# Residual staging ahead of the first layer norm (feature-major Z rows) and the engine used for the feature rounding copy

A Trainium2 kernel in Tile, reviewed for correctness before it was run.

## The reference

~~~python
import math
import jax, jax.numpy as jnp
from jax import lax
import numpy as np
D_MODEL = 1024
BATCH = 1
SEQ = 1024
DEPTH = 1
DEC_BATCH = 8
DEC_SEQ = 1
PAST_LEN = 8192
PAGE_SIZE = 128
N_M_HEADS = 4
M_HEAD_DIM = D_MODEL // N_M_HEADS
M_WIDTH = N_M_HEADS * M_HEAD_DIM
CHUNK = 64
POOL_WINDOWS = (2, 4, 8, 16)
N_POOL_GROUPS = len(POOL_WINDOWS)
POOL_GROUP_DIM = D_MODEL // N_POOL_GROUPS
POOL_WIDTH = N_POOL_GROUPS * POOL_GROUP_DIM
POOL_BUF = max(POOL_WINDOWS) - 1
N_MEM = 256
N_X_HEADS = 4
X_HEAD_DIM = D_MODEL // N_X_HEADS
X_WIDTH = N_X_HEADS * X_HEAD_DIM
D_FF = ((8 * D_MODEL // 3 + 127) // 128) * 128
CONV_WIDTH = 3
N_BRANCH = 3
ALPHA = (2.0 * DEPTH) ** 0.25
BETA = (8.0 * DEPTH) ** -0.25
LN_EPS = 1e-5
NEG = -1e30
IN_SPLITS = (M_WIDTH, M_WIDTH, M_WIDTH, M_WIDTH, N_M_HEADS, N_M_HEADS, POOL_WIDTH, X_WIDTH, N_BRANCH * D_MODEL)
IN_WIDTH = sum(IN_SPLITS)
IN_OFFSETS = tuple(int(v) for v in np.cumsum(IN_SPLITS)[:-1])
F_GATE_OFF = 4 * M_WIDTH + N_M_HEADS
kernel_name = "hybrid_mlstm_pool_memxattn_step"
def layer_norm(x, g, b):
    xf = x.astype(jnp.float32)
    mu = jnp.mean(xf, axis=-1, keepdims=True)
    var = jnp.mean(jnp.square(xf - mu), axis=-1, keepdims=True)
    return ((xf - mu) * lax.rsqrt(var + LN_EPS) * g.astype(jnp.float32) + b.astype(jnp.float32)).astype(x.dtype)
def mlstm_chunkwise(q, k, v, ig, lf, C0, n0, m0):
    B, L, H, Dk = q.shape
    f32 = jnp.float32
    Lc = min(CHUNK, L)
    nc = -(-L // Lc)
    pad = nc * Lc - L
    q = q.astype(f32)
    k = k.astype(f32) * (Dk ** -0.5)
    v = v.astype(f32)
    ig = ig.astype(f32)
    lf = lf.astype(f32)
    if pad:
        p4 = ((0, 0), (0, pad), (0, 0), (0, 0))
        p3 = ((0, 0), (0, pad), (0, 0))
        q, k, v = jnp.pad(q, p4), jnp.pad(k, p4), jnp.pad(v, p4)
        ig = jnp.pad(ig, p3, constant_values=NEG)
        lf = jnp.pad(lf, p3)
    def to_chunks(t):
        return jnp.moveaxis(t.reshape((B, nc, Lc) + t.shape[2:]), 1, 0)
    causal = jnp.tril(jnp.ones((Lc, Lc), dtype=bool))[None, :, :, None]
    def step(carry, inp):
        C, n, m = carry
        qc, kc, vc, ic, fc = inp
        b = jnp.cumsum(fc, axis=1)
        a = ic - b
        mt = b + jnp.maximum(m[:, None, :], lax.cummax(a, axis=1))
        inter = jnp.exp(m[:, None, :] + b - mt)
        logd = a[:, None, :, :] + b[:, :, None, :] - mt[:, :, None, :]
        dmat = jnp.exp(jnp.where(causal, logd, NEG))
        s = jnp.einsum('bthd,bshd->btsh', qc, kc) * dmat
        num = jnp.einsum('btsh,bshd->bthd', s, vc) + inter[..., None] * jnp.einsum('bthd,bhde->bthe', qc, C)
        den = jnp.sum(s, axis=2) + inter * jnp.einsum('bthd,bhd->bth', qc, n)
        h = num / jnp.maximum(jnp.abs(den), jnp.exp(-mt))[..., None]
        mL = mt[:, -1]
        bL = b[:, -1]
        ws = jnp.exp(a + bL[:, None] - mL[:, None])
        decay = jnp.exp(m + bL - mL)
        kw = kc * ws[..., None]
        C_new = decay[..., None, None] * C + jnp.einsum('bshd,bshe->bhde', kw, vc)
        n_new = decay[..., None] * n + jnp.sum(kw, axis=1)
        return (C_new, n_new, mL), h
    (C, n, m), h = lax.scan(step, (C0.astype(f32), n0.astype(f32), m0.astype(f32)),
                            tuple(to_chunks(t) for t in (q, k, v, ig, lf)))
    h = jnp.moveaxis(h, 0, 1).reshape(B, nc * Lc, H, Dk)[:, :L]
    return h, C, n, m
def pool_mix(u, buf, pos0, w_pool, pool_scale):
    B, L, _ = u.shape
    P = POOL_BUF
    ext = jnp.concatenate([buf.astype(u.dtype), u], axis=1)
    extf = ext.astype(jnp.float32)
    cs = jnp.concatenate([jnp.zeros((B, 1, POOL_WIDTH), jnp.float32), jnp.cumsum(extf, axis=1)], axis=1)
    pos = pos0 + jnp.arange(L, dtype=jnp.int32)
    outs = []
    for g, w in enumerate(POOL_WINDOWS):
        lo, hi = g * POOL_GROUP_DIM, (g + 1) * POOL_GROUP_DIM
        wsum = cs[:, P + 1:P + 1 + L, lo:hi] - cs[:, P + 1 - w:P + 1 - w + L, lo:hi]
        cnt = jnp.minimum(w, pos + 1).astype(jnp.float32)[None, :, None]
        outs.append(wsum / cnt - extf[:, P:, lo:hi])
    d = jnp.stack(outs, axis=2).astype(u.dtype)
    y = jnp.einsum('blgc,gce->blge', d, w_pool).reshape(B, L, POOL_WIDTH) * pool_scale
    return y, ext[:, -P:]
def mem_kv(mem, w_kv):
    B = mem.shape[0]
    kv = (mem @ w_kv).reshape(B, N_MEM, 2, N_X_HEADS, X_HEAD_DIM)
    return kv[:, :, 0], kv[:, :, 1]
def mem_xattn(xq, mk, mv, w_x_out):
    B, L, _ = xq.shape
    q = xq.reshape(B, L, N_X_HEADS, X_HEAD_DIM).astype(jnp.float32)
    s = jnp.einsum('blhd,bmhd->bhlm', q, mk.astype(jnp.float32)) * (X_HEAD_DIM ** -0.5)
    p = jax.nn.softmax(s, axis=-1)
    o = jnp.einsum('bhlm,bmhd->blhd', p, mv.astype(jnp.float32)).astype(xq.dtype)
    return o.reshape(B, L, X_WIDTH) @ w_x_out
def conv_ffn(x, buf, w_up, conv_w, conv_b, w_down):
    L = x.shape[1]
    hup = x @ w_up
    ext = jnp.concatenate([buf.astype(hup.dtype), hup], axis=1)
    c = ext[:, 0:L] * conv_w[0] + ext[:, 1:L + 1] * conv_w[1] + ext[:, 2:L + 2] * conv_w[2] + conv_b
    a, b = jnp.split(c, 2, axis=-1)
    return (jax.nn.gelu(a) * b) @ w_down, ext[:, -(CONV_WIDTH - 1):]
def trunk_layer(x, mk, mv, C0, n0, m0, pbuf, cbuf, pos0,
                w_in, b_in, mh_g, w_m_out, w_pool, pool_scale, w_x_out, w_o,
                ln1_g, ln1_b, w_up, conv_w, conv_b, w_down, ln2_g, ln2_b):
    B, L, _ = x.shape
    proj = x @ w_in + b_in
    q, k, v, o, ig, fg, u, xq, gates = jnp.split(proj, IN_OFFSETS, axis=-1)
    hs = lambda t: t.reshape(B, L, N_M_HEADS, M_HEAD_DIM)
    lf = jax.nn.log_sigmoid(fg.astype(jnp.float32))
    ht, C, n, m = mlstm_chunkwise(hs(q), hs(k), hs(v), ig, lf, C0, n0, m0)
    hc = jax.nn.sigmoid(hs(o).astype(jnp.float32)) * ht
    mu = jnp.mean(hc, axis=-1, keepdims=True)
    var = jnp.mean(jnp.square(hc - mu), axis=-1, keepdims=True)
    hn = (hc - mu) * lax.rsqrt(var + LN_EPS) * mh_g.reshape(N_M_HEADS, M_HEAD_DIM).astype(jnp.float32)
    y_m = hn.reshape(B, L, M_WIDTH).astype(x.dtype) @ w_m_out
    y_p, pbuf_new = pool_mix(u, pbuf, pos0, w_pool, pool_scale)
    y_x = mem_xattn(xq, mk, mv, w_x_out)
    g = jax.nn.sigmoid(gates.reshape(B, L, N_BRANCH, D_MODEL))
    mix = (g[:, :, 0] * y_m + g[:, :, 1] * y_p + g[:, :, 2] * y_x) @ w_o
    x = layer_norm(ALPHA * x + mix, ln1_g, ln1_b)
    f, cbuf_new = conv_ffn(x, cbuf, w_up, conv_w, conv_b, w_down)
    x = layer_norm(ALPHA * x + f, ln2_g, ln2_b)
    return (x, C.astype(C0.dtype), n.astype(n0.dtype), m.astype(m0.dtype),
            pbuf_new.astype(pbuf.dtype), cbuf_new.astype(cbuf.dtype))
def setup_inputs(seed: int = 0) -> dict:
    key = jax.random.key(seed)
    ks = iter(jax.random.split(key, 40))
    def nrm(shape, scale):
        return scale * jax.random.normal(next(ks), shape, jnp.float32)
    d = {}
    d['x_prompt'] = nrm((BATCH, SEQ, D_MODEL), 1.0)
    d['mem_prompt'] = nrm((BATCH, N_MEM, D_MODEL), 1.0)
    d['x_sample'] = nrm((DEC_BATCH, DEC_SEQ, D_MODEL), 1.0)
    d['cache_mem_k'] = nrm((DEPTH, DEC_BATCH, N_MEM, N_X_HEADS, X_HEAD_DIM), 1.0)
    d['cache_mem_v'] = nrm((DEPTH, DEC_BATCH, N_MEM, N_X_HEADS, X_HEAD_DIM), 1.0)
    d['state_C'] = nrm((DEPTH, DEC_BATCH, N_M_HEADS, M_HEAD_DIM, M_HEAD_DIM), 1.0)
    d['state_n'] = nrm((DEPTH, DEC_BATCH, N_M_HEADS, M_HEAD_DIM), 1.0)
    d['state_m'] = nrm((DEPTH, DEC_BATCH, N_M_HEADS), 1.0)
    d['state_pool'] = nrm((DEPTH, DEC_BATCH, POOL_BUF, POOL_WIDTH), 1.0)
    d['state_conv'] = nrm((DEPTH, DEC_BATCH, CONV_WIDTH - 1, 2 * D_FF), 1.0)
    d['ln_in_g'] = 1.0 + nrm((D_MODEL,), 0.02)
    d['ln_in_b'] = nrm((D_MODEL,), 0.02)
    d['w_in'] = nrm((DEPTH, D_MODEL, IN_WIDTH), D_MODEL ** -0.5)
    b_in = nrm((DEPTH, IN_WIDTH), 0.02)
    d['b_in'] = b_in.at[:, F_GATE_OFF:F_GATE_OFF + N_M_HEADS].add(jnp.linspace(3.0, 6.0, N_M_HEADS))
    d['mh_g'] = 1.0 + nrm((DEPTH, M_WIDTH), 0.02)
    d['w_m_out'] = nrm((DEPTH, M_WIDTH, D_MODEL), M_WIDTH ** -0.5)
    d['w_pool'] = nrm((DEPTH, N_POOL_GROUPS, POOL_GROUP_DIM, POOL_GROUP_DIM), POOL_GROUP_DIM ** -0.5)
    d['pool_scale'] = 1.0 + nrm((DEPTH, POOL_WIDTH), 0.02)
    d['w_mem_kv'] = nrm((DEPTH, D_MODEL, 2 * X_WIDTH), D_MODEL ** -0.5)
    d['w_x_out'] = nrm((DEPTH, X_WIDTH, D_MODEL), X_WIDTH ** -0.5)
    d['w_o'] = nrm((DEPTH, D_MODEL, D_MODEL), BETA * D_MODEL ** -0.5)
    d['ln1_g'] = 1.0 + nrm((DEPTH, D_MODEL), 0.02)
    d['ln1_b'] = nrm((DEPTH, D_MODEL), 0.02)
    d['w_up'] = nrm((DEPTH, D_MODEL, 2 * D_FF), D_MODEL ** -0.5)
    d['conv_w'] = nrm((DEPTH, CONV_WIDTH, 2 * D_FF), CONV_WIDTH ** -0.5)
    d['conv_b'] = nrm((DEPTH, 2 * D_FF), 0.02)
    d['w_down'] = nrm((DEPTH, D_FF, D_MODEL), BETA * D_FF ** -0.5)
    d['ln2_g'] = 1.0 + nrm((DEPTH, D_MODEL), 0.02)
    d['ln2_b'] = nrm((DEPTH, D_MODEL), 0.02)
    return d
def reference(x_prompt, mem_prompt, x_sample, cache_mem_k, cache_mem_v, state_C, state_n, state_m,
              state_pool, state_conv, ln_in_g, ln_in_b, w_in, b_in, mh_g, w_m_out, w_pool, pool_scale,
              w_mem_kv, w_x_out, w_o, ln1_g, ln1_b, w_up, conv_w, conv_b, w_down, ln2_g, ln2_b):
    dt = x_prompt.dtype
    xp = layer_norm(x_prompt, ln_in_g, ln_in_b)
    xs = layer_norm(x_sample, ln_in_g, ln_in_b)
    pC, pn, pm, ppool, pconv, pmk, pmv = [], [], [], [], [], [], []
    sC, sn, sm, spool, sconv = [], [], [], [], []
    for l in range(DEPTH):
        w = (w_in[l], b_in[l], mh_g[l], w_m_out[l], w_pool[l], pool_scale[l], w_x_out[l], w_o[l],
             ln1_g[l], ln1_b[l], w_up[l], conv_w[l], conv_b[l], w_down[l], ln2_g[l], ln2_b[l])
        mk, mv = mem_kv(mem_prompt, w_mem_kv[l])
        xp, C1, n1, m1, pb1, cb1 = trunk_layer(
            xp, mk, mv,
            jnp.zeros((BATCH, N_M_HEADS, M_HEAD_DIM, M_HEAD_DIM), dt),
            jnp.zeros((BATCH, N_M_HEADS, M_HEAD_DIM), dt),
            jnp.zeros((BATCH, N_M_HEADS), dt),
            jnp.zeros((BATCH, POOL_BUF, POOL_WIDTH), dt),
            jnp.zeros((BATCH, CONV_WIDTH - 1, 2 * D_FF), dt),
            0, *w)
        pC.append(C1); pn.append(n1); pm.append(m1); ppool.append(pb1); pconv.append(cb1)
        pmk.append(mk); pmv.append(mv)
        xs, C2, n2, m2, pb2, cb2 = trunk_layer(
            xs, cache_mem_k[l], cache_mem_v[l], state_C[l], state_n[l], state_m[l],
            state_pool[l], state_conv[l], PAST_LEN, *w)
        sC.append(C2); sn.append(n2); sm.append(m2); spool.append(pb2); sconv.append(cb2)
    return (xp, xs,
            jnp.stack(pC), jnp.stack(pn), jnp.stack(pm), jnp.stack(ppool), jnp.stack(pconv),
            jnp.stack(pmk), jnp.stack(pmv),
            jnp.stack(sC), jnp.stack(sn), jnp.stack(sm), jnp.stack(spool), jnp.stack(sconv))
_first_inputs = setup_inputs
def setup_inputs(seed=0):
    import zlib
    import numpy as np
    out = dict(_first_inputs(seed))
    spreads = {}
    factors = {'cache_mem_k': 2.745,
     'mh_g': 8.0,
     'pool_scale': 8.0,
     'ln1_b': 2.706,
     'conv_b': 6.21,
     'ln2_g': 3.122,
     'ln2_b': 2.739}
    for name, (base, spread) in spreads.items():
        noise = np.random.default_rng([zlib.crc32(name.encode()), seed]).standard_normal(out[name].shape)
        drawn = base * np.exp(spread * noise) if base else spread * noise
        out[name] = __import__('jax').numpy.asarray(drawn.astype(out[name].dtype))
    for name, factor in factors.items():
        out[name] = (out[name] * factor).astype(out[name].dtype)
    return out
_narrow_inputs = setup_inputs
def setup_inputs(seed=0):
    out = dict(_narrow_inputs(seed))
    wider = {'mh_g': 4.34, 'pool_scale': 4.98, 'ln2_g': 3.52, 'ln2_b': 3.51}
    for name, times in wider.items():
        mean = out[name].mean()
        out[name] = (mean + times * (out[name] - mean)).astype(out[name].dtype)
    return out
_drawn_inputs = setup_inputs
def setup_inputs(seed=0):
    import zlib
    import numpy as np
    out = dict(_drawn_inputs(seed))
    spreads = {}
    factors = {}
    for name, (base, spread) in spreads.items():
        noise = np.random.default_rng([zlib.crc32(name.encode()), seed]).standard_normal(out[name].shape)
        drawn = base * np.exp(spread * noise) if base else spread * noise
        out[name] = __import__('jax').numpy.asarray(drawn.astype(out[name].dtype))
    for name, factor in factors.items():
        out[name] = (out[name] * factor).astype(out[name].dtype)
    return out
~~~

## The kernel before

This version passed the check below.

Parts that the change does not touch are left out, as marked.

~~~python
from contextlib import ExitStack
import concourse.bass as bass
import concourse.tile as tile
from concourse import mybir
from concourse.masks import make_identity
from concourse._compat import with_exitstack
F32 = mybir.dt.float32
F32R = mybir.dt.float32r
AF = mybir.ActivationFunctionType
OP = mybir.AluOpType
AX = mybir.AxisListType
D = 1024
T = 1024
NS = 8
TT = T + NS
ALPHA = 2.0 ** 0.25
EPS = 1e-5
FF = 2816
NFF = FF // 128
OFF_G, OFF_U, OFF_XQ, OFF_GATE = 4096, 4104, 5128, 6152
PASSES = (((640, 392), (8, 5, 6, 7)), ((256, 384), (2, 3, 4)), ((0, 256), (0, 1)))
CHUNKS = ((0, 384), (384, 384), (768, 264))
NH = 21
NW = 3
NEG = -1e30
EARLY = 4
PARTS = 2
SHARE = 0.1
AGE = 2.0
GRAIN = 0.6
class Side:
    def __init__(self, lanes):
        self.lanes = [[] for _ in range(lanes)]
        self.credit = [0.0] * lanes
        self.done = set()
    def add(self, lane, name, gen):
        self.lanes[lane].append((name, gen))
    def step(self, i):
# ... lines 39 to 80 left out
def tile_hybrid_step(ctx: ExitStack, tc: tile.TileContext, x_prompt, mem_prompt, x_sample, cache_mem_k,
# ... lines 82 to 88 left out
    cp = ctx.enter_context(tc.tile_pool(name="consts", bufs=1))
    xp = ctx.enter_context(tc.tile_pool(name="xT", bufs=1))
    wp = ctx.enter_context(tc.tile_pool(name="weights", bufs=2))
    hp = ctx.enter_context(tc.tile_pool(name="rows", bufs=NH))
    pp = ctx.enter_context(tc.tile_pool(name="psum", bufs=1, space=bass.MemoryType.PSUM))
    dp = ctx.enter_context(tc.tile_pool(name="scratch", bufs=1, space=bass.MemoryType.DRAM))
    uid = [0]
    def nm(s):
        uid[0] += 1
        return f"{s}_{uid[0]}"
    def H(s, dt=F32):
        return hp.tile([128, TT], dt, tag="h", name=nm(s))
    def PS(s="ps"):
        return pp.tile([128, 512], F32, tag="s", bufs=5, name=nm(s))
    def DR(s, shape):
        return dp.tile(shape, F32, tag=nm(s), name=nm(s))
    def raw_f(t):
        return t.bitcast(F32)
    side = Side(2)
    ident = cp.tile([128, 128], F32, name="ident")
    make_identity(nc, ident)
    cmask = cp.tile([128, 128], F32, name="cmask")
    nc.gpsimd.memset(cmask, 0.0)
    nc.gpsimd.affine_select(out=cmask, in_=cmask, pattern=[[1, 128]], compare_op=OP.is_ge, fill=NEG,
                            base=0, channel_multiplier=-1)
    warm = cp.tile([128, 1], F32, name="warm")
    nc.scalar.activation(warm, ident[:, 0:1], AF.Copy)
    wz = cp.tile([128, 128], mybir.dt.bfloat16, name="wz")
    nc.vector.memset(wz, 0.0)
# ... lines 118 to 120 left out
    xhi = xp.tile([128, 8, TT], F32R, name="xhi")
    xlo = xp.tile([128, 8, TT], F32R, name="xlo")
    units = []
    def weight_tile(s, tag, bufs, dt):
        t = wp.tile([128, 1024], dt, tag=tag, bufs=bufs, name=nm(tag)) if s.tile is None else s.tile(dt)
        return t[:, :s.nk * s.w].rearrange("p (k c) -> p k c", k=s.nk)
    def load(s):
        t = H("raw")[:, :1024] if s.early else wp.tile([128, 1024], F32, tag="raw", bufs=2, name=nm("raw"))
        s.raw = t[:, :s.nk * s.w].rearrange("p (k c) -> p k c", k=s.nk)
        nc.sync.dma_start(s.raw, s.src)
    def split_part(s, k):
# ... lines 132 to 135 left out
        ks = slice(k * n, (k + 1) * n)
        nc.scalar.activation(s.hi[:, ks], s.raw[:, ks], AF.Copy)
        (nc.gpsimd if s.pool else nc.vector).tensor_sub(s.lo[:, ks], s.raw[:, ks], raw_f(s.hi[:, ks]))
    def run_units(first_loads):
        order, last_use = [], {}
        for i, u in enumerate(units):
            if isinstance(u.split, Split):
                if u.split not in order:
                    order.append(u.split)
                last_use[u.split] = i
# ... lines 146 to 148 left out
        def load_more(first=0):
            while len(here) < len(order):
                n = len(here)
                s = order[n]
                if n < first or n < min(split + 2, free + NW + 1) or s.early and n < split + EARLY:
                    load(s)
                    here[n] = clock
                else:
                    break
        def tick(us, force=False):
            nonlocal split, part, clock, last
            clock += us
            if split not in here or not (split < free + NW or order[split].tile):
                return
            if not force and (clock - last < space or clock - here[split] < AGE):
                return
            last = clock
# ... lines 166 to 172 left out
        for i, u in enumerate(units):
# ... lines 174 to 180 left out
            tick(0.0)
            if i + 2 < len(units) and units[i + 2].ahead:
                units[i + 2].ahead()
            for c0, n in u.chunks:
                ci = CHUNKS.index((c0, n)) if (c0, n) in CHUNKS else 0
                if u.need:
                    u.need(ci)
                dense += 1
                wide = u.wide and dense % 2
                p = PS("pd") if wide else pp.tile([128, 512], F32, tag="d", bufs=3, name=nm("pd"))
                seq = []
                for k in range(u.nk):
                    xh, xl = u.mov(k, c0, n)
                    wh = u.split.hi[:, k, u.col:u.col + u.m]
                    seq += [(wh, xh), (wh, xl)]
                    if u.split.lo is not None:
                        seq.append((u.split.lo[:, k, u.col:u.col + u.m], xh))
                us = 0.0
                for j, (a, b) in enumerate(seq):
                    nc.tensor.matmul(p[:u.m, :n], lhsT=a, rhs=b, start=j == 0, stop=j == len(seq) - 1)
                    us += u.ratio * max(n, 256) / 2400.0
                    if us >= GRAIN and len(seq) - j > 3:
                        tick(us)
                        side.advance(us)
                        us = 0.0
                post[:] = [g for g in post if next(g, g) is not g]
                g = u.evac(ci, c0, n, p)
                if g:
# ... lines 209 to 227 left out
    def mov_x(k, c0, n):
        return xhi[:, k, c0:c0 + n], xlo[:, k, c0:c0 + n]
    w_in2 = w_in[0]
    rowsA = hp.tile([128, 128], F32, tag="h", name="rowsA")
    rowsB = hp.tile([128, 128], F32, tag="h", name="rowsB")
    rowsC = hp.tile([128, 128], F32, tag="h", name="rowsC")
# ... lines 234 to 239 left out
    def load_x(i):
        xt[i] = H(f"x{i}")
        if i < 8:
            nc.sync.dma_start(xt[i][:, :D], x_prompt[0, i * 128:(i + 1) * 128, :])
        else:
            nc.sync.dma_start(xt[i][:NS, :D], x_sample[:, 0, :])
    def load_rows():
        for dst, src, n in ((0, b_in[0, :4096], 32), (32, b_in[0, OFF_U:], 40), (72, mh_g[0], 8),
# ... lines 248 to 258 left out
    bg = cp.tile([64, 1], F32, name="bg")
    wg = cp.tile([128, 8, 8], F32, name="wg")
    m0 = cp.tile([4, NS], F32, name="m0")
    colA = cp.tile([128, 120], F32, name="colA")
    colB = cp.tile([128, 176], F32, name="colB")
    kbias = cp.tile([128, 8], F32, name="kbias")
    def bias_in(f):
        return colA[:, f:f + 1]
    U0, XQ0, GT0, MH, PSC, LIG, LIB, L1G, L1B = 32, 40, 48, 72, 80, 88, 96, 104, 112
    def make_cols():
        p = PS()
        nc.tensor.transpose(p[:, :120], rowsA[:120], ident[:120, :120])
        nc.vector.tensor_copy(colA, p[:, :120])
        nc.vector.tensor_scalar_mul(kbias, colA[:, 8:16], 1.0 / 16.0)
    def make_conv_cols():
        p = PS()
        nc.tensor.transpose(p[:, :88], rowsB[:88], ident[:88, :88])
        nc.tensor.transpose(p[:, 88:176], rowsC[:88], ident[:88, :88])
        nc.vector.tensor_copy(colB, p[:, :176])
    sp = ctx.enter_context(tc.tile_pool(name="small", bufs=4))
    half = cp.tile([128, 1], F32, name="half")
    nc.vector.memset(half, -0.5)
    def ln_stats(parts, n):
        st = sp.tile([128, 2, 6], F32, name=nm("st"), tag="st")
        for i, p in enumerate(parts):
            nc.vector.bn_stats(st[:n, i, :], p)
        return mean_dev(st, len(parts), n)
    def mean_dev(st, parts, n):
        mv = sp.tile([128, 2], F32, name=nm("mv"), tag="mv")
        nc.vector.bn_aggr(mv[:n], st[:n, :parts, :])
        rs = sp.tile([128, 1], F32, name=nm("rs"), tag="rs")
        nc.vector.tensor_scalar_add(rs[:n], mv[:n, 1:2], EPS)
        nc.gpsimd.tensor_tensor(out=rs[:n], in0=rs[:n], in1=half[:n], op=OP.pow)
        return mv, rs
    def normalise(out, src, mv, rs, n):
        nc.vector.tensor_scalar(out, src, mv[:n, 0:1], rs[:n], op0=OP.subtract, op1=OP.mult)
    def minus_mean(mv, rs, n):
        nb = sp.tile([128, 1], F32, name=nm("nb"), tag="nb")
        nc.vector.scalar_tensor_tensor(nb[:n], mv[:n, 0:1], -1.0, rs[:n], op0=OP.mult, op1=OP.mult)
        return nb
    def to_features(rows, c0, n, g0, b0, wait, per=1):
        for f in range(8):
            p = PS()
            for j, (t, m) in enumerate(rows):
                nc.tensor.transpose(p[:, j * 128:j * 128 + m], t[:m, f * 128:(f + 1) * 128], ident[:m, :m])
            tmp = cur[0].tile([128, 392], F32, tag="tmp", bufs=3, name=nm("tmp"))
            nc.scalar.activation(tmp[:, :n], p[:, :n], AF.Identity, bias=colA[:, b0 + f:b0 + f + 1],
                                 scale=colA[:, g0 + f:g0 + f + 1])
            nc.vector.tensor_copy(xhi[:, f, c0:c0 + n], tmp[:, :n])
            nc.vector.tensor_sub(xlo[:, f, c0:c0 + n], tmp[:, :n], raw_f(xhi[:, f, c0:c0 + n]))
            if f % per == per - 1:
                yield wait * per
    def rows_of(t):
        return 128 if t < 8 else NS
    def g_rows_in():
        st = {}
        for i in range(10):
            if i < 9:
                m = rows_of(i)
                st[i] = ln_stats([xt[i][:m, :512], xt[i][:m, 512:D]], m)
            if i:
                m = rows_of(i - 1)
                normalise(xt[i - 1][:m, :D], xt[i - 1][:m, :D], *st[i - 1], m)
                ready.append(i - 1)
            yield 2.8
    def g_ln_in():
        for c, (c0, n) in enumerate(CHUNKS):
            tiles = (3 * c, 3 * c + 1, 3 * c + 2)
            while tiles[-1] not in ready:
                yield 1.0
            yield 2.0
            yield from to_features([(xt.pop(i), rows_of(i)) for i in tiles], c0, n, LIG, LIB, 1.0)
            ready.append(f"in{c}")
    ready = []
    def wait_for(what):
        while what not in ready:
            side.advance(0.5)
    ph = ExitStack()
    cur = [ph.enter_context(tc.tile_pool(name="phase0", bufs=2))]
    def next_phase(name):
        flush()
        ph.close()
        cur[0] = ph.enter_context(tc.tile_pool(name=name, bufs=2))
    def GX(s, bufs=4):
        return cur[0].tile([128, TT], F32, tag="gx", bufs=bufs, name=nm(s))
    def K1(p=128, w=256, dt=F32):
        return cur[0].tile([128, 258], dt, tag="k1", bufs=9, name=nm("k1"))[:p, :w]
    memT = [[H(f"memT{i}{p}", F32R)[:, :1024].rearrange("p (k c) -> p k c", k=4) for i in range(2)]
            for p in "hl"]
    def mem_transposes():
        for k in range(8):
            p = PS()
            for i in range(2):
                nc.tensor.transpose(p[:, i * 128:(i + 1) * 128], memr[i][:, k * 128:(k + 1) * 128], ident)
            a, b = memT[0][k // 4][:, k % 4, :], memT[1][k // 4][:, k % 4, :]
            nc.scalar.activation(a, p[:, :256], AF.Copy)
            nc.vector.tensor_sub(b, p[:, :256], raw_f(a))
    def mov_mem(k, c0, n):
        return memT[0][k // 4][:, k % 4, c0:c0 + n], memT[1][k // 4][:, k % 4, c0:c0 + n]
# ... lines 358 to 360 left out
    def kv_unit(j, split, col):
        f = j % 8
        def evac(ci, c0, n, p):
            if j % 4 == 0:
                kvH[j // 4] = H("kvT")
            t = kvT[j] = kvH[j // 4][:, (j % 4) * 256:(j % 4 + 1) * 256]
            nc.scalar.activation(t, p[:, :256], AF.Copy)
        return Unit(split, col, 8, mov_mem, evac, chunks=((0, 256),))
    def g_kv_rows():
        for w in range(2):
            rows = [H("kvr") for _ in range(2)]
            for f in range(8):
                q = PS()
                t = kvT[8 * w + f]
                for i in range(2):
                    nc.tensor.transpose(q[:, i * 128:(i + 1) * 128], t[:, i * 128:(i + 1) * 128], ident)
                for i in range(2):
                    nc.vector.tensor_copy(rows[i][:, f * 128:(f + 1) * 128], q[:, i * 128:(i + 1) * 128])
                if not w:
                    nc.sync.dma_start(ktD[f // 2][:, f % 2, :], t)
                yield 2.0
# ... lines 382 to 388 left out
    for j, (s, c) in enumerate(weight_pairs(w_mem_kv[0], 0, 2048)):
        u = kv_unit(j, s, c)
        s.pool = j > 1
        s.early = True
        if j == 0:
# ... lines 394 to 398 left out
        if j == 1:
            def second():
                load_x(1)
                load_x(2)
                side.add(0, "rows_in", g_rows_in())
            u.before = second
        if j == 3:
            u.before = lambda: (make_cols(), side.add(1, "ln_in", g_ln_in()))
        if 4 <= j <= 9:
            u.before = lambda i=j - 1: load_x(i)
# ... lines 409 to 413 left out
    RT = cp.tile([128, 8, 4, 4], F32, name="RT")
    dec = cp.tile([128, 4, 8], F32, name="dec")
    decS = cp.tile([128, 32], F32, name="decS")
    wsS = cp.tile([128, 32], F32, name="wsS")
    scol = cp.tile([32, 3], F32, name="scol")
    sD = DR("sD", [3, 32])
    smpT = cp.tile([128, 4, 2, 32], F32, name="smpT")
# ... lines 421 to 424 left out
    def gate_prepare():
        w = H("gatew", F32R)[:, :800].rearrange("p (k c) -> p k c", k=8)
        GateSplit.hi = w
        nc.vector.memset(raw_f(w), 0.0)
        for i, o in ((0, 0), (4, 32)):
            nc.vector.tensor_copy(w[:, :, o:o + 4], wg[:, :, i:i + 4])
            nc.vector.tensor_sub(w[:, :, 64 + o:68 + o], wg[:, :, i:i + 4], raw_f(w[:, :, o:o + 4]))
        gate_rows["i"], gate_rows["f"] = H("gi"), H("gf")
    def gate_evac(ci, c0, n, p):
# ... lines 434 to 438 left out
        if ci == 2:
            side.add(0, "gates", g_gates())
    def g_gates():
        gi, gf = gate_rows["i"][0:4], gate_rows["f"][0:4]
        e, u, t = H("ge")[0:4], H("gu")[0:4], H("gt")[0:4]
        R = H("R")
# ... lines 445 to 462 left out
        b, mt = u, t
        nc.vector.tensor_tensor_scan(b[:, :T], e[:, :T], lf[:, :T], 0.0, op0=OP.mult, op1=OP.add)
        nc.vector.tensor_tensor_scan(mt[:, :T], lf[:, :T], gi[:, :T], 0.0, op0=OP.add, op1=OP.max)
        yield 6.0
        nc.vector.tensor_copy(b[:, T:], lf[:, T:])
# ... lines 468 to 497 left out
        for c in range(8):
            if c % 4 == 0:
                p = PS()
            nc.tensor.transpose(p[:, (c % 4) * 128:(c % 4 + 1) * 128], R[:, c * 128:(c + 1) * 128], ident)
            if c % 4 == 3:
                pv = p.rearrange("p (c q x) -> p c q x", c=4, q=4)
# ... lines 504 to 506 left out
        for h in range(4):
            nc.tensor.matmul(p[:, h * 8:(h + 1) * 8], lhsT=ident[:, 96 + h:97 + h].to_broadcast([128, 128]),
                             rhs=R[:, :T].rearrange("p (c t) -> p c t", t=128)[:, :, 127], start=True, stop=True)
        nc.vector.tensor_copy(dec.rearrange("p h c -> p (h c)"), p[:, :32])
        yield 1.0
    units.append(Unit(GateSplit, 0, 8, mov_x, gate_evac, m=100,
                      need=lambda ci: wait_for(f"in{ci}")))
    units[-1].after = lambda: side.add(1, "kv_rows", g_kv_rows())
    hnD = [DR(f"hnD{p}", [4, 2, 128, TT]) for p in "hl"]
    heads = {}
    def head_unit(h, what, kt, split, col):
        f = {"q": 0, "k": 8, "v": 16, "o": 24}[what] + 2 * h + kt
        qi = "qkvo".index(what)
        def evac(ci, c0, n, p):
# ... lines 521 to 528 left out
            elif what == "v":
                nc.vector.tensor_scalar_add(t[:, c0:c0 + n], p[:, :n], bias_in(f))
            else:
                nc.scalar.activation(t[:, c0:c0 + n], p[:, :n], AF.Identity, bias=bias_in(f))
            if ci == 2 and what != "o":
                nc.gpsimd.tensor_copy(smpT[:, qi, kt, h * 8:(h + 1) * 8], t[:, T:])
            if ci == 2 and what == "o" and kt == 1:
                for k in range(2):
                    t = heads[h, "o", k]
# ... lines 538 to 553 left out
    def g_mlstm(h):
        Q, K, V, O = ([heads[h, w, k] for k in range(2)] for w in "qkvo")
        C1 = cur[0].tile([128, 2, 258], F32, tag="C1", bufs=1, name=nm("C1"))
        CH = H("CH", F32R)
# ... lines 558 to 599 left out
        def B(c):
# ... lines 601 to 625 left out
            r = sp.tile([128, 1], F32, tag="r", name=nm("r"))
# ... lines 627 to 634 left out
        def Cc(c):
# ... lines 636 to 639 left out
            t = [cur[0].tile([128, 2, 128], F32R, tag="hn", bufs=2, name=nm("hh")) for _ in range(2)]
# ... lines 641 to 665 left out
    def g_sample_mlstm():
# ... lines 667 to 683 left out
        s1 = cp.tile([32, 4], F32, name="s1")
# ... lines 685 to 699 left out
        kwT = cp.tile([128, 2, 32], F32, name="kwT")
# ... lines 701 to 776 left out
        sh = cp.tile([128, 2, 2, 32], F32R, name="sh")
# ... lines 778 to 789 left out
    XQ, OT, KV = {}, {}, {}
# ... lines 791 to 802 left out
    def g_xattn(h):
        kv = KV.pop(h)
        KT, VT = ([t[:, x * 512:(x + 1) * 512].rearrange("p (q c) -> p q c", q=2) for x in range(2)]
                  for t in (H("KT", F32R), H("VT", F32R)))
        OT[h] = [[H(f"oT{h}{k}{p}", F32R) for p in "hl"] for k in range(2)]
        P = {}
# ... lines 809 to 822 left out
        def A(i):
# ... lines 824 to 827 left out
            s = sp.tile([128, 2], F32, tag="mx", name=nm("mx"))
# ... lines 829 to 869 left out
    Pm = cp.tile([128, 2, 128], F32R, name="Pm")
    def g_sample_xattn(h):
# ... lines 872 to 891 left out
        sc = sp.tile([128, 2, 8], F32, tag="sc", name=nm("sc"))
# ... lines 893 to 905 left out
        s = sp.tile([128, 2], F32, tag="mx", name=nm("mx"))
# ... lines 907 to 945 left out
        q = sp.tile([128, 2, 16], F32, tag="ot", name=nm("ot"))
# ... lines 947 to 953 left out
    GD = [[DR(f"gD{b}{f}", [128, TT]) for f in range(8)] for b in range(3)]
# ... lines 955 to 957 left out
    def chunk_tile():
        return cur[0].tile([128, 384], F32, tag="ch", bufs=3, name=nm("ch"))
# ... lines 960 to 978 left out
    def xo1_unit(f, split, col):
        def evac(ci, c0, n, p):
            t = chunk_tile()
            nc.scalar.activation(t[:, :n], p[:, :n], AF.Copy)
            nc.gpsimd.dma_start(y1D[f][:, c0:c0 + n], t[:, :n])
        return Unit(split, col, 4, mov_o(0), evac)
    def xo2_unit(f, split, col):
# ... lines 986 to 989 left out
        def evac(ci, c0, n, p):
# ... lines 991 to 993 left out
            if ci == 2:
                nc.gpsimd.dma_start(mixD[0][f], Y1.pop(f))
                GT.pop((2, f))
        return Unit(split, col, 4, mov_o(2), evac, ahead=ahead, before=lambda: open_gate(2, f))
    def xq_units(h):
# ... lines 999 to 1003 left out
    def on(unit, attr, fn):
        old = getattr(unit, attr)
        setattr(unit, attr, (lambda: (old(), fn())) if old else fn)
    def attend(h):
        load_kv(h)
        side.add(0, f"xa{h}", g_xattn(h))
        side.add(1, f"sxa{h}", g_sample_xattn(h))
    def xo_units(half):
        n0 = len(units)
# ... lines 1013 to 1016 left out
    xq_units(0)
    on(units[n0], "before", lambda: (nc.gpsimd.memset(raw_f(Pm), 0.0), side.add(1, "smlstm", g_sample_mlstm())))
    on(units[-1], "after", lambda: attend(0))
    gate_units(0, [0, 1, 2, 3, 4, 5])
# ... lines 1021 to 1033 left out
    HN = {}
    def load_hn(k):
        HN[k] = [H(f"hn{k}{p}", F32R) for p in "hl"]
        for i in range(2):
            nc.sync.dma_start(raw_f(HN[k][i]), hnD[i][k // 2, k % 2])
    def mov_hn(k, c0, n):
        return HN[k][0][:, c0:c0 + n], HN[k][1][:, c0:c0 + n]
    def mo_unit(f, split, col):
# ... lines 1042 to 1045 left out
        def evac(ci, c0, n, p):
# ... lines 1047 to 1050 left out
            if ci == 2:
                nc.sync.dma_start(mixD[1][f], MX.pop(f))
                GT.pop((0, f))
        return Unit(split, col, 8, mov_hn, evac, ahead=ahead, before=lambda: open_gate(0, f))
    for i, k in ((8, 0), (6, 1), (4, 2), (2, 3)):
# ... lines 1056 to 1061 left out
    sel = cp.tile([120, 4, 8], F32, name="sel")
    inv = cp.tile([128, 16], F32, name="inv")
    pws = cp.tile([128, 8, 8], F32, name="pws")
# ... lines 1065 to 1086 left out
    DT = {}
    MH_, ML_ = {}, {}
    def u_unit(f, split, col):
# ... lines 1090 to 1100 left out
        def pooled(u):
# ... lines 1102 to 1111 left out
            q = PS()
            nc.tensor.transpose(q[0:23, :128], u[:, T - 15:], ident)
            o = cur[0].tile([23, 128], F32, tag="pt", bufs=2, name=nm("pt"))
            nc.vector.tensor_copy(o, q[0:23, :128])
# ... lines 1116 to 1124 left out
            DT[f] = [H(f"d{f}{p}", F32R) for p in "hl"]
            nc.scalar.activation(DT[f][0], d, AF.Copy)
            nc.vector.tensor_sub(DT[f][1], d, raw_f(DT[f][0]))
        return Unit(split, col, 8, mov_x, evac)
    def mov_d(g):
# ... lines 1130 to 1133 left out
    def po_unit(f, split, col):
        def ahead():
# ... lines 1136 to 1139 left out
            nc.sync.dma_start(MX[f], mixD[1][f])
        order = CHUNKS[::-1] if f > 5 else CHUNKS
        def evac(ci, c0, n, p):
            if f not in MH_:
                MH_[f], ML_[f] = H(f"mh{f}", F32R), H(f"ml{f}", F32R)
            cs = slice(c0, c0 + n)
            g, y = GT[1, f][:, cs], MX[f][:, cs]
            nc.vector.scalar_tensor_tensor(g, p[:, :n], colA[:, PSC + f:PSC + f + 1], g, op0=OP.mult, op1=OP.mult)
            return mixed(y, g, cs, order[2][0] == c0)
        def mixed(y, g, cs, last):
            (nc.vector if f == 7 else nc.gpsimd).tensor_add(y, y, g)
            yield
            nc.scalar.activation(MH_[f][:, cs], y, AF.Copy)
            nc.vector.tensor_sub(ML_[f][:, cs], y, raw_f(MH_[f][:, cs]))
            if last:
                GT.pop((1, f))
                MX.pop(f)
        return Unit(split, col, 2, mov_d(f // 2), evac, chunks=order, ahead=ahead,
                    before=(lambda: open_gate(1, f)) if f < 4 else None)
    g1 = weight_pairs(w_in2, OFF_GATE + 1024, 1024)
    uw = weight_pairs(w_in2, OFF_U, 1024)
    on(units[-2], "before", pool_consts)
    def po(f):
        units.append(po_unit(f, *pw[f]))
    pw = [x for g in range(4) for x in weight_pairs(w_pool[0, g], 0, 256, nk=2)]
    def us(*fs):
        for f in fs:
            units.append(u_unit(f, *uw[f]))
    n0 = len(units)
    us(0, 1, 2, 3)
    on(units[n0], "before", lambda: (next_phase("phase_pool"), pool_sums()))
    for f in (0, 2):
        po(f)
        po(f + 1)
        us(4 + f, 5 + f)
    for f in (4, 6):
        for i in (f, f + 1):
            units.append(gate_unit(1, i, *g1[i], False))
        po(f)
        po(f + 1)
    for u in units[n0:]:
        u.wide = True
    Z = {}
    def mov_mix(k, c0, n):
        return MH_[k][:, c0:c0 + n], ML_[k][:, c0:c0 + n]
    def wo_unit(chunk, tiles, f, split, col):
        def evac(ci, c0, n, p):
            if tiles[-1] not in Z:
                for t in tiles:
                    Z[t] = H(f"z{t}")[:, :1024].rearrange("p (f t) -> p f t", f=8) if t < 8 else \
                        cur[0].tile([128, 8, NS], F32, tag="zs", bufs=1, name="zs")
            tmp = cur[0].tile([128, 392], F32, tag="tmp", bufs=3, name=nm("ztmp"))
            nc.vector.scalar_tensor_tensor(tmp[:, :n], raw_f(xhi[:, f, c0:c0 + n]), ALPHA, p[:, :n], op0=OP.mult,
                                           op1=OP.add)
            for t in tiles:
                a, m = t * 128, rows_of(t)
                nc.vector.scalar_tensor_tensor(Z[t][:, f, :], raw_f(xlo[:, f, a:a + m]), ALPHA,
                                               tmp[:, a - c0:a - c0 + m], op0=OP.mult, op1=OP.add)
        return Unit(split, col, 8, mov_mix, evac, chunks=(chunk,))
    XN = {}
    def g_rows1(tiles):
        st = {}
        for i in range(len(tiles) + 1):
            if i < len(tiles):
                t, m = tiles[i], rows_of(tiles[i])
                p = [PS(), PS()]
                for f in range(8):
                    nc.tensor.transpose(p[f // 4][:m, (f % 4) * 128:(f % 4 + 1) * 128], Z[t][:, f, :], ident)
                st[t] = p, *ln_stats([q[:m] for q in p], m)
                Z.pop(t)
            if i:
                t, m = tiles[i - 1], rows_of(tiles[i - 1])
                p, mv, rs = st.pop(t)
                XN[t] = cur[0].tile([128, D], F32, tag="xn", bufs=3, name=nm("xn"))
                nb = minus_mean(mv, rs, m)
                for h in range(2):
                    nc.scalar.activation(XN[t][:m, h * 512:(h + 1) * 512], p[h][:m], AF.Identity, bias=nb[:m],
                                         scale=rs[:m])
            if i == 3 and tiles[0] == 8:
                few_to_features(XN.pop(8))
            yield 2.6
    def few_to_features(rows):
        p = PS()
        for f in range(8):
            nc.tensor.transpose(p[:, f * NS:(f + 1) * NS], rows[:NS, f * 128:(f + 1) * 128], ident[:NS, :NS])
        tmp = cur[0].tile([128, 8, NS], F32, tag="zs", bufs=1, name="xs")
        for f in range(8):
            nc.scalar.activation(tmp[:, f], p[:, f * NS:(f + 1) * NS], AF.Identity,
                                 bias=colA[:, L1B + f:L1B + f + 1], scale=colA[:, L1G + f:L1G + f + 1])
        nc.vector.tensor_copy(xhi[:, :, T:], tmp)
        nc.vector.tensor_sub(xlo[:, :, T:], tmp, raw_f(xhi[:, :, T:]))
    def g_ln1(tiles):
        while tiles[-1] not in XN:
            yield 1.0
        yield 2.0
        tiles = [t for t in tiles if t < 8]
        yield from to_features([(XN[t], 128) for t in tiles], tiles[0] * 128, len(tiles) * 128, L1G, L1B, 1.5)
        ready.append(f"ln1{tiles[-1]}")
    wo = {}
    for i, (chunk, tiles) in enumerate(PASSES):
        pairs = list(enumerate(weight_pairs(w_o[0], 0, 1024)))[::-1 if i % 2 else 1]
        for j, (f, sc) in enumerate(pairs):
            if i == 0 or j >= NW:
                wo[f] = sc
                sc[0].pool = i+j>1 and (i < 2 or j % 3)
            units.append(wo_unit(chunk, tiles, f, *wo[f]))
            if i == 0 and j == 0:
                on(units[-1], "before", lambda: next_phase("phase2"))
        on(units[-1], "after", lambda t=tiles, i=i: (side.add(0, f"rows1{i}", g_rows1(t)),
                                                             side.add(1, f"ln1{i}", g_ln1(t))))
    on(units[-1], "after", lambda: side.add(0, "sconv", g_state_conv()))
    CA, GH, RW = {}, {}, {}
    Z2 = {}
    STT = {}
    TL = {}
    def g_state_conv():
        stT = STT[0] = H("stT")[:, :704].rearrange("p (f j b) -> p f j b", f=44, j=2)
        rows = []
        for q in range(6):
            n = 8 if q < 5 else 4
            t = H("sconv")
            for j in range(2):
                nc.sync.dma_start(t[j * 8:(j + 1) * 8, :n * 128], state_conv[0, :, j, q * 1024:q * 1024 + n * 128])
            rows.append((n, t))
        yield 5.0
        for q, (n, t) in enumerate(rows):
            p = PS()
            for i in range(n):
                nc.tensor.transpose(p[:, i * 16:(i + 1) * 16], t[:16, i * 128:(i + 1) * 128], ident[:16, :16])
            nc.vector.tensor_copy(stT[:, q * 8:q * 8 + n].rearrange("p f j b -> p (f j b)"), p[:, :n * 16])
            yield 1.0
        nc.sync.dma_start(s_conv[0, :, 0], state_conv[0, :, 1])
    def up_unit(ft, split, col):
        isb = ft >= NFF
        j = ft % NFF
        box = {}
        def evac(ci, c0, n, p):
            if not box:
                box["n"] = 0
                box["r"] = cur[0].tile([128, TT], F32, tag="hup", bufs=2, name=nm("hup")) if ft > 1 else H("hup")
                box["c"] = H(f"cv{ft}")
                if j % 2 == 0 and not isb:
                    TL[j // 2] = sp.tile([128, 4, 10], F32, tag="tl", bufs=2, name=nm("tl"))
            rw, cc = box["r"], box["c"]
            nc.scalar.activation(rw[:, c0:c0 + n], p[:, :n], AF.Copy)
            nc.scalar.activation(cc[:, c0:c0 + n], p[:, :n], AF.Identity, bias=colB[:, 132 + ft:133 + ft],
                                 scale=colB[:, 88 + ft:89 + ft])
# ... lines 1287 to 1289 left out
        def convolved(rw, cc):
# ... lines 1291 to 1293 left out
            for a, b in ((cc[:, 1:T], (rw[:, :T - 1], w1)), (cc[:, 2:T], (rw[:, :T - 2], w0)),
                         (cc[:, T:], (STT[0][:, ft, 1, :], w1)), (cc[:, T:], (STT[0][:, ft, 0, :], w0))):
                nc.vector.scalar_tensor_tensor(a, b[0], b[1], a, op0=OP.mult, op1=OP.add)
            yield
            if not isb:
                nc.scalar.activation(cc, cc, AF.Gelu_apprx_tanh)
                CA[j] = cc
                return
            nc.gpsimd.tensor_mul(cc, CA.pop(j), cc)
            if j % 2:
                q = PS()
                for i in range(4):
                    nc.tensor.transpose(q[0:10, i * 128:(i + 1) * 128], tl[:, i, :], ident)
                o = cur[0].tile([10, 512], F32, tag="ot", bufs=2, name=nm("ot"))
                nc.vector.tensor_copy(o, q[0:10, :])
                for half in range(2):
                    a = half * FF + (j - 1) * 128
                    nc.sync.dma_start(p_conv[0, 0, :, a:a + 256], o[0:2, half * 256:(half + 1) * 256])
                    nc.sync.dma_start(s_conv[0, :, 1, a:a + 256], o[2:10, half * 256:(half + 1) * 256])
            for _ in range(1 if j < NFF - 1 else 3):
                yield
            GH[j] = [H(f"g{j}{p}", F32R) for p in "hl"]
            nc.scalar.activation(GH[j][0], cc, AF.Copy)
            nc.vector.tensor_sub(GH[j][1], cc, raw_f(GH[j][0]))
        return Unit(split, col, 8, mov_x, evac)
    def mov_g(j0):
# ... lines 1320 to 1323 left out
    def down_unit(j0, nk, f, split, col, chunks=CHUNKS, after=None):
        def evac(ci, c0, n, p):
            cs = slice(c0, c0 + n)
            if j0 == 0:
                if ci == 0:
                    Z2[f] = H(f"z2{f}")
                nc.vector.scalar_tensor_tensor(Z2[f][:, cs], raw_f(xhi[:, f, cs]), ALPHA, p[:, :n], op0=OP.mult,
                                               op1=OP.add)
                nc.vector.scalar_tensor_tensor(Z2[f][:, cs], raw_f(xlo[:, f, cs]), ALPHA, Z2[f][:, cs], op0=OP.mult,
                                               op1=OP.add)
            else:
                nc.vector.tensor_add(Z2[f][:, cs], p[:, :n], Z2[f][:, cs])
            if f == 7 and chunks is CHUNKS and ci == 2:
                for k in range(nk):
                    GH.pop(j0 + k)
        return Unit(split, col, nk, mov_g(j0), evac, chunks=chunks, after=after)
    def up_half(p, isb):
        c0 = (FF if isb else 0) + p * 256
        for i, (s, c) in enumerate(weight_pairs(w_up[0], c0, 256)):
            units.append(up_unit((NFF if isb else 0) + 2 * p + i, s, c))
    def down(j0, nk):
        for f, (s, c) in enumerate(weight_pairs(w_down[0], 0, 1024, k0=j0, nk=nk)):
# ... lines 1346 to 1379 left out
    LP = {}
    def ln2_half(t, h):
        m = rows_of(t)
        if h == 0:
            LP[t] = [PS(), PS()], sp.tile([128, 2, 6], F32, name=nm("st"), tag="st")
        p, st = LP[t][0][h], LP[t][1]
        for f in range(4):
            nc.tensor.transpose(p[:m, f * 128:(f + 1) * 128], Z2[4 * h + f][:, t * 128:t * 128 + m], ident)
        nc.vector.bn_stats(st[:m, h, :], p[:m])
    def ln2_dev(t):
        m = rows_of(t)
        p, st = LP[t]
        mv, rs = mean_dev(st, 2, m)
        LP[t] = p, mv, rs, minus_mean(mv, rs, m)
    def ln2_out(t, slow):
        m = rows_of(t)
        p, mv, rs, nb = LP.pop(t)
        y = H("y")
        dst = y_prompt[0, t * 128:(t + 1) * 128] if t < 8 else y_sample[:, 0]
        yh = [y[:m, :512], y[:m, 512:D]]
        g, b = ([gb[x][:m, :512], gb[x][:m, 512:D]] for x in range(2))
        nc.scalar.activation(yh[1], p[1][:m], AF.Identity, bias=nb[:m], scale=rs[:m])
        nc.vector.scalar_tensor_tensor(yh[0], p[0][:m], mv[:m, 0:1], g[0], op0=OP.subtract, op1=OP.mult)
        nc.vector.scalar_tensor_tensor(yh[0], yh[0], rs[:m], b[0], op0=OP.mult, op1=OP.add)
        nc.sync.dma_start(dst[:, :512], yh[0])
        e = nc.gpsimd if slow else nc.vector
        e.tensor_mul(yh[1], yh[1], g[1])
        e.tensor_add(yh[1], yh[1], b[1])
# ... lines 1408 to 1419 left out
    last[-1][0].tile = lambda dt: cur[0].tile([128, TT], dt, tag="hup", bufs=2, name=nm("wl"))
    for i, (chunk, tiles) in enumerate(PASSES):
        for f, (s, c) in enumerate(last):
            units.append(down_unit(18, 4, f, s, c, chunks=(chunk,)))
            if i == 0 and f == 0:
                on(units[-1], "before", load_gb)
        if i < 2:
            on(units[-1], "after", lambda i=i, tiles=tiles: side.add(0, f"ln2{i}", g_ln2(tiles)))
        else:
            on(units[-3], "after", lambda: [ln2_half(t, 0) for t in tiles])
    for u in units[n1:]:
# ... lines 1431 to 1439 left out
_INS = ['x_prompt', 'mem_prompt', 'x_sample', 'cache_mem_k', 'cache_mem_v', 'state_C', 'state_n', 'state_m',
        'state_pool', 'state_conv', 'ln_in_g', 'ln_in_b', 'w_in', 'b_in', 'mh_g', 'w_m_out', 'w_pool', 'pool_scale',
        'w_mem_kv', 'w_x_out', 'w_o', 'ln1_g', 'ln1_b', 'w_up', 'conv_w', 'conv_b', 'w_down', 'ln2_g', 'ln2_b']
_OUTS = [(1, 1024, 1024), (8, 1, 1024), (1, 1, 4, 256, 256), (1, 1, 4, 256), (1, 1, 4), (1, 1, 15, 1024),
         (1, 1, 2, 5632), (1, 1, 256, 4, 256), (1, 1, 256, 4, 256), (1, 8, 4, 256, 256), (1, 8, 4, 256), (1, 8, 4),
         (1, 8, 15, 1024), (1, 8, 2, 5632)]
def kernel(**inputs):
# ... lines 1447 to 1452 left out
    for name in _INS:
        a = _np.ascontiguousarray(inputs[name])
        arrays[f"in_{name}_dram"] = a
        args.append(nc.dram_tensor(f"in_{name}_dram", a.shape, mybir.dt.from_np(a.dtype), kind="ExternalInput").ap())
    for i, shape in enumerate(_OUTS):
        args.append(nc.dram_tensor(f"out_{i}_dram", shape, F32, kind="ExternalOutput").ap())
# ... lines 1459 to 1463 left out
~~~

## The change

The sum ALPHA*x + mix ahead of the first layer norm is kept feature-major, one full-width row tile per feature block, as the second layer norm already does with Z2. Each `wo_unit` evacuation then becomes two wide Vector instructions on one slice, in place of one wide instruction into a temporary and one narrow instruction per token tile. `g_rows1` transposes column slices of those rows and drops them all after the last token tile. The rounding copy into `xhi` moves to the Scalar engine to relieve the Vector engine, and the special choice of engine for the `w_o` weight split is dropped.

~~~diff
--- before.py
+++ after.py
@@ -303,9 +303,9 @@
                 nc.tensor.transpose(p[:, j * 128:j * 128 + m], t[:m, f * 128:(f + 1) * 128], ident[:m, :m])
             tmp = cur[0].tile([128, 392], F32, tag="tmp", bufs=3, name=nm("tmp"))
             nc.scalar.activation(tmp[:, :n], p[:, :n], AF.Identity, bias=colA[:, b0 + f:b0 + f + 1],
                                  scale=colA[:, g0 + f:g0 + f + 1])
-            nc.vector.tensor_copy(xhi[:, f, c0:c0 + n], tmp[:, :n])
+            nc.scalar.activation(xhi[:, f, c0:c0 + n], tmp[:, :n], AF.Copy)
             nc.vector.tensor_sub(xlo[:, f, c0:c0 + n], tmp[:, :n], raw_f(xhi[:, f, c0:c0 + n]))
             if f % per == per - 1:
                 yield wait * per
     def rows_of(t):
@@ -1183,19 +1183,13 @@
     def mov_mix(k, c0, n):
         return MH_[k][:, c0:c0 + n], ML_[k][:, c0:c0 + n]
     def wo_unit(chunk, tiles, f, split, col):
         def evac(ci, c0, n, p):
-            if tiles[-1] not in Z:
-                for t in tiles:
-                    Z[t] = H(f"z{t}")[:, :1024].rearrange("p (f t) -> p f t", f=8) if t < 8 else \
-                        cur[0].tile([128, 8, NS], F32, tag="zs", bufs=1, name="zs")
-            tmp = cur[0].tile([128, 392], F32, tag="tmp", bufs=3, name=nm("ztmp"))
-            nc.vector.scalar_tensor_tensor(tmp[:, :n], raw_f(xhi[:, f, c0:c0 + n]), ALPHA, p[:, :n], op0=OP.mult,
-                                           op1=OP.add)
-            for t in tiles:
-                a, m = t * 128, rows_of(t)
-                nc.vector.scalar_tensor_tensor(Z[t][:, f, :], raw_f(xlo[:, f, a:a + m]), ALPHA,
-                                               tmp[:, a - c0:a - c0 + m], op0=OP.mult, op1=OP.add)
+            if f not in Z:
+                Z[f] = H(f"z{f}")
+            z = Z[f][:, c0:c0 + n]
+            nc.vector.scalar_tensor_tensor(z, raw_f(xhi[:, f, c0:c0 + n]), ALPHA, p[:, :n], op0=OP.mult, op1=OP.add)
+            nc.vector.scalar_tensor_tensor(z, raw_f(xlo[:, f, c0:c0 + n]), ALPHA, z, op0=OP.mult, op1=OP.add)
         return Unit(split, col, 8, mov_mix, evac, chunks=(chunk,))
     XN = {}
     def g_rows1(tiles):
         st = {}
@@ -1203,11 +1197,12 @@
             if i < len(tiles):
                 t, m = tiles[i], rows_of(tiles[i])
                 p = [PS(), PS()]
                 for f in range(8):
-                    nc.tensor.transpose(p[f // 4][:m, (f % 4) * 128:(f % 4 + 1) * 128], Z[t][:, f, :], ident)
+                    nc.tensor.transpose(p[f // 4][:m, (f % 4) * 128:(f % 4 + 1) * 128], Z[f][:, t * 128:t * 128 + m], ident)
                 st[t] = p, *ln_stats([q[:m] for q in p], m)
-                Z.pop(t)
+                if t == 1:
+                    Z.clear()
             if i:
                 t, m = tiles[i - 1], rows_of(tiles[i - 1])
                 p, mv, rs = st.pop(t)
                 XN[t] = cur[0].tile([128, D], F32, tag="xn", bufs=3, name=nm("xn"))
@@ -1240,9 +1235,8 @@
         pairs = list(enumerate(weight_pairs(w_o[0], 0, 1024)))[::-1 if i % 2 else 1]
         for j, (f, sc) in enumerate(pairs):
             if i == 0 or j >= NW:
                 wo[f] = sc
-                sc[0].pool = i+j>1 and (i < 2 or j % 3)
             units.append(wo_unit(chunk, tiles, f, *wo[f]))
             if i == 0 and j == 0:
                 on(units[-1], "before", lambda: next_phase("phase2"))
         on(units[-1], "after", lambda t=tiles, i=i: (side.add(0, f"rows1{i}", g_rows1(t)),
~~~

## The check

The check is the build for the chip, then a run in the instruction-level simulator with its race detector on. The run must end, and the outputs must be finite and agree with the reference within bounds. The ways it can end:

A. it passes
B. a data race: two accesses to the same memory (SBUF, PSUM or DRAM) that nothing orders, a PSUM bank conflict among them
C. a semaphore race: a wait that different increments can meet, or an increment or clear that is not ordered with a wait and can change what the wait sees
D. deadlock or hang: instructions wait on each other for ever, whether the build finds the cycle, the simulator stops, or the run times out
E. NaN or inf turns up in an output or on the way
F. wrong values: finite, but they differ from the reference by more than the check allows
G. a read of memory that was never written or still holds another tile's data, or an access out of bounds
H. the build refuses the kernel: no space, an operand or instruction that the hardware rules do not allow, or a check of the builder such as low-precision accumulation
I. the chip stops the program with an error

## The review, before the run

**Row slots (tag "h"), the greatest risk.** `H()` draws every tile from `hp`, with `bufs=NH` and `NH = 21`. The change leaves that number alone.

Live during the `wo` passes:
- `MH_[f], ML_[f] = H(f"mh{f}", F32R), H(f"ml{f}", F32R)` for f = 0..7 gives 16 tiles. `mov_mix` reads all eight k of both in every `wo_unit`, in all three PASSES. None can be released before the matmuls of the last pass, chunk (0, 256).
- Before the change, `Z[t] = H(...)` took 3 tiles in pass 0, because tile 8 went to "zs". Each was dropped by `Z.pop(t)` right after its transposes. That makes 16 + 3 = 19, and the next pass reused the freed slots.
- After it, `if f not in Z: Z[f] = H(f"z{f}")` takes one tile per feature. Pass 0 runs f = 0..7, so it creates 8. They live until `if t == 1: Z.clear()`, which belongs to pass 2. The demand is 16 + 8 = 24 against 21.

Trace of pass 0: Z[0]..Z[4] take the last five slots at best. The evacuation of f = 5 first writes Z[5], which needs a 22nd slot.

What could free one:
- An MH_/ML_ tile needs every `wo` matmul through pass 2.
- Z[0]..Z[4] need `g_rows1`, whose transposes read `Z[f]` for all eight f, Z[5] included, and need the writes of later passes too.

Could the later matmuls run ahead and free MH_/ML_? Their accumulators are `tag="d", bufs=3`, and the wide path does not apply, since `u.wide = True` is set before the wo units are appended. The accumulators of f = 5, 6 and 7 hold all three, and each waits for an evacuation that needs a row slot. The first matmul of pass 1 then has no bank. This closes the cycle: Z[5] waits for MH_, MH_ for later matmuls, those for a "d" bank, and that bank for Z[5]. Reordering other ready work does not help. The scheduler should report it at build time.

Z2 follows the same layout safely because it lives in a later phase, when MH_ and ML_ are no longer needed.

**PSUM.** Tags "s" (5) and "d" (3) fill the eight banks given by the Trainium skill's page "PSUM — Partial Sum Buffer". The change adds no bank. `g_rows1` still uses two `PS()` per token tile.

**Indices and layout.** `Z[f][:, t * 128:t * 128 + m]` covers 1024..1031 for t = 8 with m = 8, inside TT = 1032. The output is `p[..][:m, 128 columns]`, as before. Chunk (640, 392) covers tiles 5–8, (256, 384) covers 2–4 and (0, 256) covers 0–1. Every column read was written in its own pass. Safe.

**Ordering and numerics.** The second `scalar_tensor_tensor` reads and writes the same slice `z` in place, as Z2 does, and Tile orders it. The sums are the same as before. `to_features` overwrites `xhi` only in columns whose pass has finished. Safe.

**Scalar copy into xhi.** `nc.scalar.activation(xhi[...], tmp, AF.Copy)` writes F32R from fp32, as `split_part` and `GH` already do. The following subtraction reads the rounded value back through `raw_f`. Safe.

**Tag "zs".** Only `few_to_features` uses it now, with one slot. Safe.

**Split engine.** Dropping `sc[0].pool` leaves the default, which other weights already use. Only load on the Vector engine changes.

**Release point.** `Z.clear()` at t == 1 comes after the last transposes in pass 2, so no reader loses a tile. It is correct but far too late for the slot count.

The place that deserves least trust is `Z[f] = H(f"z{f}")`: eight long-lived rows beside sixteen in a pool of 21.

A 3%, B 0.5%, C 0.5%, D 92%, E 0.5%, F 0.5%, G 1%, H 2%, I 0%.

Forecast: D.

## The result

The version deadlocked.

~~~text
DeadlockException: Deadlock detected!
Tile raw_2497_15400 (needed by I-15401, InstDMACopy from kernel.py::130) is waiting for a slot of tag 'raw' of pool 'weights' (bufs=2); all of that tag's slots are held by raw_2464_15182, raw_2486_15342.
Tile z5_2468_15215 (needed by I-15216, InstTensorScalarPtr from kernel.py::1190) is waiting for a slot of tag 'h' of pool 'rows' (bufs=21); all of that tag's slots are held by mh0_2295_13880, mh1_2302_13922, mh2_2340_14188, mh3_2347_14230, mh4_2401_14677, mh5_2406_14712, mh6_2430_14933, mh7_2435_14968, ml0_2296_13881, ml1_2303_13923, ml2_2341_14189, ml3_2348_14231, ml4_2402_14678, ml5_2407_14713, ml6_2431_14934, ml7_2436_14969, z0_2443_15035, z1_2448_15071, z2_2453_15107, z3_2458_15143, z4_2463_15179.
Tile pd_2473_15274 (needed by I-15275, InstMatmult from kernel.py::200) is waiting for a slot of tag 'd' of pool 'psum' (bufs=3); all of that tag's slots are held by pd_2467_15188, pd_2469_15218, pd_2471_15246.
If the tiles on a line above must be live at the same time, raise bufs= for their tag or give some of them another tag.
  line 1453, in kernel: with _tile.TileContext(nc) as tc:
~~~

## The repair

A later version passed the same check. Against the failing version:

~~~diff
--- before.py
+++ after.py
@@ -1173,41 +1173,44 @@
         po(f + 1)
         us(4 + f, 5 + f)
     for f in (4, 6):
         for i in (f, f + 1):
             units.append(gate_unit(1, i, *g1[i], False))
         po(f)
         po(f + 1)
     for u in units[n0:]:
         u.wide = True
-    Z = {}
+    Z, ZT = {}, {}
     def mov_mix(k, c0, n):
         return MH_[k][:, c0:c0 + n], ML_[k][:, c0:c0 + n]
     def wo_unit(chunk, tiles, f, split, col):
         def evac(ci, c0, n, p):
-            if f not in Z:
-                Z[f] = H(f"z{f}")
-            z = Z[f][:, c0:c0 + n]
+            per = 1024 // n
+            if (c0, f // per) not in ZT:
+                ZT[c0, f // per] = H(f"z{f}")
+            z = Z[c0, f] = ZT[c0, f // per][:, f % per * n:(f % per + 1) * n]
             nc.vector.scalar_tensor_tensor(z, raw_f(xhi[:, f, c0:c0 + n]), ALPHA, p[:, :n], op0=OP.mult, op1=OP.add)
             nc.vector.scalar_tensor_tensor(z, raw_f(xlo[:, f, c0:c0 + n]), ALPHA, z, op0=OP.mult, op1=OP.add)
         return Unit(split, col, 8, mov_mix, evac, chunks=(chunk,))
     XN = {}
-    def g_rows1(tiles):
+    def g_rows1(c0, tiles):
         st = {}
         for i in range(len(tiles) + 1):
             if i < len(tiles):
                 t, m = tiles[i], rows_of(tiles[i])
                 p = [PS(), PS()]
                 for f in range(8):
-                    nc.tensor.transpose(p[f // 4][:m, (f % 4) * 128:(f % 4 + 1) * 128], Z[f][:, t * 128:t * 128 + m], ident)
+                    nc.tensor.transpose(p[f // 4][:m, (f % 4) * 128:(f % 4 + 1) * 128], Z[c0, f][:, t * 128 - c0:t * 128 - c0 + m], ident)
                 st[t] = p, *ln_stats([q[:m] for q in p], m)
-                if t == 1:
-                    Z.clear()
+                if t == tiles[-1]:
+                    for d in (Z, ZT):
+                        for key in [x for x in d if x[0] == c0]:
+                            d.pop(key)
             if i:
                 t, m = tiles[i - 1], rows_of(tiles[i - 1])
                 p, mv, rs = st.pop(t)
                 XN[t] = cur[0].tile([128, D], F32, tag="xn", bufs=3, name=nm("xn"))
                 nb = minus_mean(mv, rs, m)
                 for h in range(2):
                     nc.scalar.activation(XN[t][:m, h * 512:(h + 1) * 512], p[h][:m], AF.Identity, bias=nb[:m],
                                          scale=rs[:m])
             if i == 3 and tiles[0] == 8:
@@ -1233,19 +1236,19 @@
     wo = {}
     for i, (chunk, tiles) in enumerate(PASSES):
         pairs = list(enumerate(weight_pairs(w_o[0], 0, 1024)))[::-1 if i % 2 else 1]
         for j, (f, sc) in enumerate(pairs):
             if i == 0 or j >= NW:
                 wo[f] = sc
             units.append(wo_unit(chunk, tiles, f, *wo[f]))
             if i == 0 and j == 0:
                 on(units[-1], "before", lambda: next_phase("phase2"))
-        on(units[-1], "after", lambda t=tiles, i=i: (side.add(0, f"rows1{i}", g_rows1(t)),
+        on(units[-1], "after", lambda t=tiles, i=i, c0=chunk[0]: (side.add(0, f"rows1{i}", g_rows1(c0, t)),
                                                              side.add(1, f"ln1{i}", g_ln1(t))))
     on(units[-1], "after", lambda: side.add(0, "sconv", g_state_conv()))
     CA, GH, RW = {}, {}, {}
     Z2 = {}
     STT = {}
     TL = {}
     def g_state_conv():
         stT = STT[0] = H("stT")[:, :704].rearrange("p (f j b) -> p f j b", f=44, j=2)
         rows = []
~~~

## Which parts matter

Each of these was run through the same check:

- only the part of the repair at lines 1182 to 1182 (from `Z = {}`) of the failing version: deadlocked, as before

## Why

**The fault.** Row tiles come from `hp`, with tag "h" and `bufs=NH`, and `NH = 21`. During the `wo` passes, sixteen of those slots belong to `MH_[f], ML_[f] = H(f"mh{f}", F32R), H(f"ml{f}", F32R)`. `mov_mix` reads all of them in every `wo_unit` of all three PASSES, so none is free before the matmuls of pass 2.

The change adds `if f not in Z: Z[f] = H(f"z{f}")`. That is one row per feature, eight in all, shared by the three passes. Each row is written in every pass and transposed for every token tile, so its last use lies in pass 2, where `if t == 1: Z.clear()` stands. The demand is 16 + 8 = 24 against 21. The tool's list of holders is exactly mh0–mh7, ml0–ml7 and z0–z4.

**The cycle, in code order.**
1. The mh/ml tiles are written, then z0 to z4. All 21 slots are held.
2. pd_2467 is filled for f = 5. Its reader is I-15216, the first write of z5, which finds no slot.
3. pd_2469 and pd_2471 follow. Exactly one name lies between pd_2467 and pd_2469, and it is z5_2468. One name also lies between 2469 and 2471 and between 2471 and 2473, which fits z6 and z7. So these accumulators serve f = 6 and f = 7, whose first writes come after that of z5.
4. pd_2473 is then the first accumulator of pass 1. It waits because all three "d" banks are held.

The holders of the row slots need work that stands later than z5 in the code. The mh/ml tiles need the pass 2 matmuls. z0–z4 need later evacuations and transposes. That work lies behind pd_2473. pd_2473 needs a bank of pd_2467, pd_2469 or pd_2471, and those are read by writes that stand at or behind z5. The cycle is closed.

**The repair.** Two things act together.
- Packing: `per = 1024 // n` and `ZT[c0, f // per] = H(f"z{f}")` put two features in a row for n = 392 and n = 384, and four for n = 256. Pass 0 takes 4 rows (16 + 4 = 20), pass 1 takes 4, and pass 2 takes 2.
- Lifetime: the key `c0` gives each pass its own rows, whose last readers are that pass's own transposes. The pops at `t == tiles[-1]` drop the references there.

By arithmetic neither suffices alone. Eight rows per pass is 24 in pass 0 already. Packed rows kept to the end reach 16 + 4 + 4 = 24 in pass 1. Neither half was run alone.

This is a cure: the wait has a slot to be met from, and no check is evaded. The offset `t * 128 - c0` and the `c0=chunk[0]` argument only follow the new layout. `Z, ZT = {}, {}` only declares the dictionary; run alone, it deadlocked as before.

The Scalar copy into `xhi` and the dropped `sc[0].pool` line stay in the repaired version, which passes. They are not the cause.

**Not settled.** Why raw_2464 and raw_2486 were still held is not shown, because the default of `pool` and parts of `tick` are left out. Splits queued on the Vector engine behind z5 are one possible reason, and split tiles that wait for matmuls behind pd_2473 are another. Whether the pops matter beyond the new keys was not run. Raising `NH` to 24 costs 3 × 1032 × 4 = 12,384 bytes per partition; whether that fits was not run.

## On a chip

The build stops before there is a program, so nothing reaches a chip. If the same waits were emitted anyway, the engines would wait for ever, since the Trainium skill's page "Debugging Trainium Hangs" names an unsatisfiable set of semaphore waits as a cause of kernel hangs. That such a program would hang is inferred from the code's cycle and was not run.

## The review in hindsight

The review was right, and the step that decided it was the count in tag "h": sixteen MH_/ML_ tiles plus eight Z rows against `NH = 21`. It predicted that z0–z4 would take the last five slots and that z5 would wait. The tool's list shows the same.

The second useful step was to ask whether later matmuls could run ahead and free the MH_/ML_ tiles. It closed that escape with `tag="d", bufs=3`, after checking that `u.wide = True` is set before the `wo` units exist. The pd_2473 line confirms it.

One statement was thinner than it looked. "Dropping `sc[0].pool` leaves the default, which other weights already use. Only load on the Vector engine changes." The default is in a part left out. An engine choice can also decide which queue a weight split waits in, so it bears on when a "raw" slot is released. The tool's "raw" line was not foreseen. It did not alter the outcome, since the repaired version keeps that removal and passes.

## What to carry to other kernels

When a layout change turns short-lived tiles into tiles shared by several passes, count the live tiles of that tag at the worst point again, with every long-lived tenant of the same tag included, and compare the sum with `bufs`. Check both the number of tiles per pass and the place of the last reader, because here either one alone would still exceed the 21 slots by arithmetic. Then ask whether the work that would free a slot can run ahead, and count the PSUM banks it would need. A layout that is safe in one phase, as Z2 is, can be too large in another where other tiles are still held.
